# A change to a kernel

A Trainium2 kernel in Tile. Each change is traced through the code before it is run; then its result is given, and at the end why.

## The inputs

From the reference program:

~~~python
D_MODEL = 1024
BATCH = 1
SEQ = 1024
DEPTH = 1
CHUNK = 64
Q_BLOCK = 128
CONV_WIDTH = D_MODEL // 2
CONV_K = 3
DA_HEADS = 4
DA_HEAD_DIM = 64
DA_V_DIM = 2 * DA_HEAD_DIM
DA_QK_WIDTH = 2 * DA_HEADS * DA_HEAD_DIM
DA_V_WIDTH = DA_HEADS * DA_V_DIM
D_FF = 2816
ROPE_THETA = 10000.0
NORM_EPS = 1e-6
LAMBDA_STD = 0.1
IN_SPLITS = [CONV_WIDTH, CONV_WIDTH, CONV_WIDTH, DA_QK_WIDTH, DA_QK_WIDTH, DA_V_WIDTH, D_MODEL, D_MODEL]
IN_WIDTH = sum(IN_SPLITS)
kernel_name = "hybrid_conv_diffattn_macaron_block"
_drawn_inputs = setup_inputs
def setup_inputs(seed: int = 0) -> dict:
    key = jax.random.key(seed)
    ks = jax.random.split(key, 24)
    f32 = jnp.float32
    def w(k, shape, fan_in):
        return jax.random.normal(k, shape, f32) * (fan_in ** -0.5)
    def gain(k, shape):
        return 1.0 + 0.02 * jax.random.normal(k, shape, f32)
    L = DEPTH
    return {
        "x": jax.random.normal(ks[0], (BATCH, SEQ, D_MODEL), f32),
        "norm_ffn1": gain(ks[1], (L, D_MODEL)),
        "ffn1_gate": w(ks[2], (L, D_MODEL, D_FF), D_MODEL),
        "ffn1_up": w(ks[3], (L, D_MODEL, D_FF), D_MODEL),
        "ffn1_down": w(ks[4], (L, D_FF, D_MODEL), D_FF),
        "norm_mix": gain(ks[5], (L, D_MODEL)),
        "w_in": w(ks[6], (L, D_MODEL, IN_WIDTH), D_MODEL),
        "b_gate": 0.01 * jax.random.normal(ks[7], (L, 2 * D_MODEL), f32),
        "conv_w": w(ks[8], (L, CONV_K, CONV_WIDTH), CONV_K),
        "w_conv_out": w(ks[9], (L, CONV_WIDTH, D_MODEL), CONV_WIDTH),
        "lambda_q1": LAMBDA_STD * jax.random.normal(ks[10], (L, DA_HEAD_DIM), f32),
        "lambda_k1": LAMBDA_STD * jax.random.normal(ks[11], (L, DA_HEAD_DIM), f32),
        "lambda_q2": LAMBDA_STD * jax.random.normal(ks[12], (L, DA_HEAD_DIM), f32),
        "lambda_k2": LAMBDA_STD * jax.random.normal(ks[13], (L, DA_HEAD_DIM), f32),
        "subln_g": gain(ks[14], (L, DA_V_DIM)),
        "w_attn_out": w(ks[15], (L, DA_V_WIDTH, D_MODEL), DA_V_WIDTH),
        "w_o": w(ks[16], (L, D_MODEL, D_MODEL), D_MODEL),
        "norm_ffn2": gain(ks[17], (L, D_MODEL)),
        "ffn2_gate": w(ks[18], (L, D_MODEL, D_FF), D_MODEL),
        "ffn2_up": w(ks[19], (L, D_MODEL, D_FF), D_MODEL),
        "ffn2_down": w(ks[20], (L, D_FF, D_MODEL), D_FF),
        "norm_final": gain(ks[21], (D_MODEL,)),
    }
def setup_inputs(seed=0):
    import zlib
    import numpy as np
    out = dict(_drawn_inputs(seed))
    spreads = {}
    factors = {'norm_ffn1': 4.77,
     'b_gate': 26.346,
     'lambda_q1': 200.0,
     'subln_g': 41.768,
     'norm_ffn2': 21.657,
     'norm_final': 20.915,
     'lambda_q2': 43.28,
     'lambda_k2': 8.0}
    for name, (base, spread) in spreads.items():
        noise = np.random.default_rng([zlib.crc32(name.encode()), seed]).standard_normal(out[name].shape)
        drawn = base * np.exp(spread * noise) if base else spread * noise
        out[name] = __import__('jax').numpy.asarray(drawn.astype(out[name].dtype))
    for name, factor in factors.items():
        out[name] = (out[name] * factor).astype(out[name].dtype)
    return out
~~~

## The kernel

This version passes the check below. Parts that the changes do not touch are left out, as marked.

~~~python
import math
from collections import deque
from contextlib import ExitStack
import numpy as np
import concourse.bass as bass
import concourse.tile as tile
from concourse import mybir
from concourse._compat import with_exitstack
from concourse.masks import make_identity
F32 = mybir.dt.float32
F32R = mybir.dt.float32r
AF = mybir.ActivationFunctionType
ALU = mybir.AluOpType
AX = mybir.AxisListType
P = 128
SEQ = 1024
TH = 512
D = 1024
DFF = 2816
NFP = DFF // 256
NWP = 20
EPS = 1e-6
HEADS = 4
LAM_INIT = 0.8 - 0.6 * math.exp(-0.3 * 0)
NEG_BIG = -1.5e38
C_G1, C_GM, C_G2, C_GF = 0, 8, 16, 24
C_BG = 32
C_CW = 48
C_SUB = 60
C_N = 61
SCHEME = {
    1: (((0, 0, 1), (1, 1, 1)), ((0, 0, 1), (1, 1, 1)), ((0, 0, 1), (1, 1, 1))),
    2: (((1, 0, 1), (1, 1, 1)), ((0, 0, 1),), ((1, 0, 1), (1, 1, -1))),
    3: (((0, 0, 1),), ((0, 1, 1), (1, 1, -1)), ((0, 1, 1), (1, 1, 1))),
    4: (((1, 1, 1),), ((1, 0, 1), (0, 0, -1)), ((0, 0, 1), (1, 0, 1))),
    5: (((0, 0, 1), (0, 1, 1)), ((1, 1, 1),), ((0, 0, -1), (0, 1, 1))),
    6: (((1, 0, 1), (0, 0, -1)), ((0, 0, 1), (0, 1, 1)), ((1, 1, 1),)),
    7: (((0, 1, 1), (1, 1, -1)), ((1, 0, 1), (1, 1, 1)), ((0, 0, 1),)),
}
SCHEME[8] = ((), ((1, 0, 1),), ())
SCHEME[9] = ((), ((0, 1, 1),), ())
PLAIN = {(0, 0): 2, (1, 0): 8, (0, 1): 9, (1, 1): 5}
ORDER_PAIR = (2, 4, 5, 3, 1, 7, 6)
ORDER_RES = (5, 3, 1, 7, 4, 2, 6)
class Blocks:
    def __init__(self, k, nk):
        self.k, self.nk = k, nk
        self.q = [[None, None], [None, None]]
        self.made = {}
        self.left = {}
    def tiles(self, i):
        k = self.k
        if i not in self.made:
            self.made[i] = (k.t("Q", [P, self.nk, TH], F32R), k.t("Q", [P, self.nk, TH], F32R))
        hi, lo = self.made[i]
        def one(c):
            k.combo(SCHEME[i][1], lambda kk, t: self.q[kk][t][:, c, :], hi[:, c], lo[:, c], k.b_hi_act, k.b_lo_pool, "b")
        return [lambda c=c: one(c) for c in range(self.nk)]
    def plan(self, i):
        if i in self.left or i in self.made:
            return
        self.left[i] = deque()
        def first():
            self.left[i].extend(self.tiles(i))
        self.left[i].append(None)
        def step():
            l = self.left[i]
            if not l:
                return
            if l[0] is None:
                l.popleft()
                first()
            l.popleft()()
        for _ in range(self.nk):
            self.k.bg.append(step)
        self.step = step
    def get(self, i):
        if i not in self.left and i not in self.made:
            self.plan(i)
        l = self.left[i]
        if l and l[0] is None:
            l.popleft()
            l.extend(self.tiles(i))
        while l:
            l.popleft()()
        return self.made[i]
class K:
    BUFS = {"Q": 18, "A": 4, "F": 4, "C": 10, "Sa": 2, "Sb": 2}
    AHEAD = 4
    BG = 4
    HP = 400
    add_pool = 0.75
    lo_pool = 0.25
    b_lo_pool = 0.25
    b_hi_act = 0.85
    def __init__(self, ctx, tc, io):
        self.tc = tc
        self.nc = tc.nc
        self.io = io
        self.n = 0
        ep = lambda **kw: ctx.enter_context(tc.tile_pool(**kw))
        self.sb = ep(name="sb", bufs=1)
        self.psum = ep(name="psum", bufs=1, space=bass.MemoryType.PSUM)
        self.dram = ep(name="dram", bufs=1, space=bass.MemoryType.DRAM)
        self.acc = {}
        self.queue = deque()
        self.bg = deque()
        self.rot = self.na = 0
        self.half = None
    def t(self, tag, shape, dtype=F32, bufs=None):
        self.n += 1
        return self.sb.tile(shape, dtype, tag=tag, name=f"{tag}_{self.n}", bufs=bufs or self.BUFS.get(tag, 1))
    def C(self, dtype=F32):
        return self.t("C", [P, TH], dtype)
    PS_BUFS = {"ps": 2, "sc": 2, "ot": 1, "at": 1}
    def ps(self, tag="ps"):
        self.n += 1
        w = SEQ if tag == "sc" else TH
        return self.psum.tile([P, w], F32, tag=tag, name=f"{tag}_{self.n}", bufs=self.PS_BUFS[tag])
    def psd(self):
        kind = ("ps", "sc", "half", "at", "ot", "sc", "half", "ps")[self.rot % 8]
        self.rot += 1
        if kind == "half":
            return self.half
        r = self.ps(kind)
        if kind == "sc":
            self.half = r[:, TH:]
            return r[:, :TH]
        return r
    def dt(self, name, shape):
        return self.dram.tile(shape, F32, tag=name, name=name)
    def submit(self, prep, run):
        self.queue.append((run, prep()))
        if len(self.queue) > self.AHEAD:
            self.step()
    def step(self):
        run, a = self.queue.popleft()
        run(a)
    def flush(self):
        while self.queue:
            self.step()
        self.rot, self.half = 0, None
    def background(self, n=None):
        for _ in range(min(len(self.bg), n or self.BG)):
            self.bg.popleft()()
    def share(self, key, frac):
        a = self.acc.get(key, 0.0) + frac
        hit = a >= 1.0 - 1e-9
        self.acc[key] = a - 1.0 if hit else a
        return hit
    def tt(self, out, a, b, op, pool=0.0, key="tt"):
        e = self.nc.gpsimd if self.share(key, pool) else self.nc.vector
        e.tensor_tensor(out, a, b, op)
    def split(self, src, hi, lo, hi_act=1.0, lo_pool=0.0, key="s"):
        if self.share(key + "h", hi_act):
            self.nc.scalar.copy(hi, src)
        else:
            self.nc.vector.tensor_copy(hi, src)
        self.tt(lo, src, hi.bitcast(F32), ALU.subtract, lo_pool, key + "l")
    def combo(self, terms, get, hi, lo, hi_act, lo_pool, key):
        a = get(terms[0][0], terms[0][1])
        if len(terms) == 2:
            b = get(terms[1][0], terms[1][1])
            s = self.t("S" + key, [P, TH])
            n = 1
            for d in a.shape[1:]:
                n *= d
            s = s[:, :n]
            if len(a.shape) == 3:
                s = s.rearrange("p (a b) -> p a b", b=a.shape[2])
            self.tt(s, a, b, ALU.add if terms[1][2] > 0 else ALU.subtract, self.add_pool, "add")
            a = s
        self.split(a, hi, lo, hi_act, lo_pool, key)
    def make_a(self, i, get, nk):
        self.na += 1
        o = self.t("AF"[self.na % 2], [P, 2, nk, P], F32R)
        self.combo(SCHEME[i][0], get, o[:, 0], o[:, 1], 1.0, self.lo_pool, "a")
        return o
    def mm3(self, ps, a, b, nk):
        hi, lo = b
        mm = self.nc.tensor.matmul
        for k in range(nk):
            mm(ps, a[:, 0, k], hi[:, k], start=k == 0, stop=False)
            mm(ps, a[:, 0, k], lo[:, k], start=False, stop=False)
            mm(ps, a[:, 1, k], hi[:, k], start=False, stop=k == nk - 1)
    def load_raw(self, src):
        r = self.t("Q", [P, 2, 8, P])
        self.nc.sync.dma_start(r, src)
        return r
    def pair_jobs(self, raw, B, done, order=ORDER_PAIR):
        nc = self.nc
        left, C = {}, {}
        for i in order:
            for (o, t, s) in SCHEME[i][2]:
                left[o, t] = left.get((o, t), 0) + 1
        def job(n, i):
            def prep():
                return self.make_a(i, lambda o, k: raw[:, o, 4 * k : 4 * k + 4, :], 4)
            def run(a):
                b = B.get(i)
                ps = self.psd()
                self.mm3(ps, a, b, 4)
                if n + 1 < len(order):
                    B.plan(order[n + 1])
                self.background()
                for (o, t, s) in SCHEME[i][2]:
                    if (o, t) not in C:
                        C[o, t] = self.C()
                        if s > 0:
                            nc.scalar.copy(C[o, t], ps)
                        else:
                            nc.scalar.mul(C[o, t], ps, -1.0)
                    else:
                        nc.vector.tensor_tensor(C[o, t], C[o, t], ps, ALU.add if s > 0 else ALU.subtract)
                    left[o, t] -= 1
                    if left[o, t] == 0:
                        done(o, t, C[o, t])
            return prep, run
        return [job(n, i) for n, i in enumerate(order)]
    def plain_jobs(self, raws, B, dones):
        made, acc = {}, {}
        def job(x, o, t, n, kk):
            def prep():
                if t == 0:
                    self.na += 1
                    a = made[x, o, kk] = self.t("AF"[self.na % 2], [P, 2, 4, P], F32R)
                    self.split(raws[x][:, o, 4 * kk : 4 * kk + 4, :], a[:, 0], a[:, 1], 1.0, self.lo_pool, "a")
                return made[x, o, kk]
            def run(a):
                hi, lo = B.get(PLAIN[kk, t])
                if n == 0:
                    acc[x, o, t] = self.psd()
                ps = acc[x, o, t]
                mm = self.nc.tensor.matmul
                for q in range(4):
                    mm(ps, a[:, 0, q], hi[:, q], start=n == q == 0, stop=False)
                    mm(ps, a[:, 0, q], lo[:, q], start=False, stop=False)
                    mm(ps, a[:, 1, q], hi[:, q], start=False, stop=n == 1 and q == 3)
                self.background()
                if n == 1:
# ... lines 241 to 245 left out
    def two(self, a, b, first):
        if first:
            return [a[0], b[0], a[1], b[1]] + a[2:] + b[2:]
        return [x for ab in zip(a, b) for x in ab]
    def res_chunk(self, B, Wq, h, nk, scale, done=None, pre=None):
# ... lines 251 to 255 left out
        def job(n, i, j):
            def prep():
                if n == 0 and j == 0:
                    B.get(i)
                if j == 0 and n + 1 < 7:
                    B.plan(ORDER_RES[n + 1])
                return self.make_a(i, lambda o, k: Wq[o][k][:, :nk, j * P : (j + 1) * P], nk)
            def run(a):
                b = B.get(i)
                ps = self.psd()
                self.mm3(ps, a, b, nk)
                self.background(2 if done is None else None)
                for (o, t, s) in SCHEME[i][2]:
                    hs = h[o][t][:, j, :]
                    nc.vector.scalar_tensor_tensor(hs, ps, scale * s, hs, ALU.mult, ALU.add)
                    if done is not None and last[o, t] == i:
                        done(o, t, j)
            return prep, run
        for n, i in enumerate(ORDER_RES):
            if n == 4 and pre is not None:
                pre()
            for j in range(4):
                self.submit(*job(n, i, j))
    def rstd(self, ps, n, width, light=False):
        nc = self.nc
        y = self.C()[:, :width]
        v = self.C()[:, :width]
        nc.scalar.activation(y, ps, AF.Abs_reciprocal_sqrt, bias=self.eps, scale=1.0 / n)
        nc.vector.tensor_scalar(v, ps, 0.5 / n, 0.5 * EPS, ALU.mult, ALU.add)
        a = self.C()[:, :width]
        if light:
            nc.scalar.activation(a, y, AF.Square)
            nc.gpsimd.tensor_tensor(v, a, v, ALU.mult)
        else:
            nc.vector.tensor_tensor(a, y, y, ALU.mult)
            nc.vector.tensor_tensor(v, a, v, ALU.mult)
        nc.vector.scalar_tensor_tensor(a, v, -1.5, y, ALU.add, ALU.mult)
        return a
    def setup(self):
        nc = self.nc
        self.cst = self.t("cst", [P, C_N])
        nc.sync.dma_start(self.cst, self.io["consts"])
        self.ones = self.t("ones", [P, P])
        nc.vector.memset(self.ones, 1.0)
        self.eps = self.t("eps", [P, 1])
        nc.vector.memset(self.eps, EPS)
        self.ng = self.t("ng", [P, 32])
        nc.vector.tensor_scalar(self.ng, self.cst[:, 0:32], -1.0, None, ALU.mult)
    def ffn_loads(self, wg, wu):
        return [self.load_raw(wg[0]), self.load_raw(wu[0])]
    def ffn_in(self, raws, B, wg, wu, gd, j0=0):
        nc = self.nc
        for j in range(j0, NFP):
            rg, ru = raws
            G = {}
            def gate_done(o, t, c, G=G):
                G[o, t] = c
                nc.scalar.activation(c, c, AF.Silu)
            def up_done(o, t, c, G=G, j=j):
                g = G[o, t]
                self.tt(g, g, c, ALU.mult, 0.75, "gu")
                nc.sync.dma_start(gd[o][t][:, j, :], g)
            if j == 0:
                jobs = self.plain_jobs((rg, ru), B, (gate_done, up_done))
            else:
                jobs = self.two(self.pair_jobs(rg, B, gate_done), self.pair_jobs(ru, B, up_done), False)
            for n, (p, r) in enumerate(jobs):
                if n == 2 and j + 1 < NFP:
                    raws = [self.load_raw(wg[j + 1]), self.load_raw(wu[j + 1])]
                self.submit(p, r)
    OUT = 0.25, 0.25, 0.75, 0.85
    CH = ((0, 3), (3, 7), (7, 11))
    def ffn_out(self, hsrc, gd, wd, done, pre=None):
# ... lines 329 to 332 left out
        for c, (j0, j1) in enumerate(self.CH):
            nk = j1 - j0
            B = Blocks(self, nk)
# ... lines 336 to 349 left out
            if c == len(self.CH) - 1:
                done.h = h
                self.res_chunk(B, Wq, h, nk, 0.5, done, pre)
            else:
                self.res_chunk(B, Wq, h, nk, 0.5)
        self.lo_pool, self.b_lo_pool, self.add_pool, self.b_hi_act = normal
    def load_h(self, src):
        h = [[None, None], [None, None]]
        for t in range(2):
            for o in range(2):
                h[o][t] = self.t("Q", [P, 4, TH])
                self.nc.sync.dma_start(h[o][t], src[o][t])
        return h
class Finish:
    def __init__(self, k, gcol, spill):
        self.k, self.gcol, self.spill = k, gcol, spill
        self.h = None
        self.st, self.cnt = {}, {0: 0, 1: 0}
        self.B = Blocks(k, 4)
    def __call__(self, o, t, j):
        k, nc = self.k, self.k.nc
        src = self.h[o][t][:, j, :]
        sq = k.C()
        nc.scalar.activation(sq, src, AF.Square)
        if t not in self.st:
            self.st[t] = sq
        else:
            k.tt(self.st[t], self.st[t], sq, ALU.add)
        if self.B.q[o][t] is None:
            self.B.q[o][t] = k.t("Q", [P, 4, TH])
        c = self.gcol + 4 * o + j
        nc.scalar.activation(self.B.q[o][t][:, j, :], src, AF.Copy, scale=k.ng[:, c : c + 1])
        if self.spill is not None and j == 3:
            nc.sync.dma_start(self.spill[o][t], self.h[o][t])
        self.cnt[t] += 1
        if self.cnt[t] == 8:
            k.bg.append(lambda: self.scale(t))
            for a in range(2):
                for b in range(4):
                    k.bg.append(lambda a=a, b=b: self.apply(t, a, b))
            self.after(t)
    def scale(self, t):
        k = self.k
        ps = k.psd()
        with k.tc.high_priority(offset=k.HP):
            k.nc.tensor.matmul(ps, k.ones, self.st[t], start=True, stop=True)
            self.r = k.rstd(ps, D, TH)
    def apply(self, t, a, b):
        u = self.B.q[a][t][:, b, :]
        with self.k.tc.high_priority(offset=self.k.HP):
            self.k.tt(u, u, self.r, ALU.mult, 0.35, "u")
    def after(self, t):
        for i in (2, 8) if t == 0 else (5, 9):
            self.B.plan(i)
class Start:
    def __init__(self, k, x, wg, wu, gd):
        nc = k.nc
        self.k, self.gd = k, gd
        self.h = [[None, None], [None, None]]
        raws = [k.t("Q", [P, 2, 8, P]) for _ in range(2)]
        self.st, self.r, self.s, self.A, self.acc, self.G = {}, {}, {}, {}, {}, {}
        self.B = Blocks(k, 4)
        self.B.q = self.h
        dma = nc.sync.dma_start
        for kk in range(2):
            q = slice(4 * kk, 4 * kk + 4)
            h = self.h[kk][0] = k.t("Q", [P, 4, TH])
            dma(h[:, 0:2], x[kk][0][:, 0:2])
            dma(raws[0][:, 0, q], wg[:, 0, q])
            dma(h[:, 2:4], x[kk][0][:, 2:4])
            dma(raws[0][:, 1, q], wg[:, 1, q])
            for o in range(2):
                dma(raws[1][:, o, q], wu[:, o, q])
            self.s[kk, 0] = k.t("Q", [P, 4, TH], F32R), k.t("Q", [P, 4, TH], F32R)
        for kk in range(2):
            self.h[kk][1] = k.t("Q", [P, 4, TH])
            dma(self.h[kk][1], x[kk][1])
            self.s[kk, 1] = k.t("Q", [P, 4, TH], F32R), k.t("Q", [P, 4, TH], F32R)
        self.raws = raws
    WARM = 20
    def gain(self, o, j, neg=False):
        c = C_G1 + 4 * o + j
        return (self.k.ng if neg else self.k.cst)[:, c : c + 1]
    def operand(self, o, t, js):
        nc = self.k.nc
        hi, lo = self.s[o, t]
        for j in js:
            src = self.h[o][t][:, j]
            nc.scalar.activation(hi[:, j], src, AF.Copy, scale=self.gain(o, j))
            nc.vector.scalar_tensor_tensor(lo[:, j], src, self.gain(o, j), hi[:, j].bitcast(F32), ALU.mult, ALU.subtract)
    def squares(self, o, t, pool):
        k, nc = self.k, self.k.nc
        for j in range(4):
            sq = k.C()
            nc.scalar.activation(sq, self.h[o][t][:, j], AF.Square)
            if t not in self.st:
                self.st[t] = sq
            else:
                k.tt(self.st[t], self.st[t], sq, ALU.add, pool, "st")
    def norm(self, t):
        k, nc = self.k, self.k.nc
        ps = k.psd()
        nc.tensor.matmul(ps, k.ones, self.st[t], start=True, stop=True)
        self.r[t] = k.rstd(ps, D, TH)
    def apply(self, t, o):
        for j in range(4):
            u = self.h[o][t][:, j]
            self.k.nc.vector.scalar_tensor_tensor(u, u, self.gain(o, j, True), self.r[t], ALU.mult, ALU.mult)
    def weights(self, x, o, kk):
        k = self.k
        k.na += 1
        a = self.A[x, o, kk] = k.t("AF"[k.na % 2], [P, 2, 4, P], F32R)
        k.split(self.raws[x][:, o, 4 * kk : 4 * kk + 4, :], a[:, 0], a[:, 1], 1.0, 0.5, "pa")
    def mm(self, x, o, t, kk):
        k = self.k
        if kk == 0:
            self.acc[x, o] = k.psd()
        ps, a, (hi, lo) = self.acc[x, o], self.A[x, o, kk], self.s[kk, t]
        for q in range(4):
            for n, (y, z) in enumerate(((0, hi), (0, lo), (1, hi))):
                k.nc.tensor.matmul(ps, a[:, y, q], z[:, q], start=kk == q == n == 0, stop=kk == 1 and q == 3 and n == 2)
    def ev(self, x, o, t):
        k, nc = self.k, self.k.nc
        c = k.C()
        nc.vector.scalar_tensor_tensor(c, self.acc.pop((x, o)), -1.0, self.r[t], ALU.mult, ALU.mult)
        if x == 0:
            nc.scalar.activation(c, c, AF.Silu)
            self.G[o, t] = c
        else:
            g = self.G[o, t]
            k.tt(g, g, c, ALU.mult, 1.0, "gu")
            nc.sync.dma_start(self.gd[o][t][:, 0, :], g)
    def run(self, load):
        k = self.k
        XO = [(0, 0), (0, 1), (1, 0), (1, 1)]
        B = self.B.get
        warm = k.psd()
        for _ in range(self.WARM):
            k.nc.tensor.matmul(warm[:, :P], k.ones, k.ones, start=True, stop=True)
        self.operand(0, 0, (0, 1))
        self.weights(0, 0, 0)
        self.operand(0, 0, (2, 3))
        self.mm(0, 0, 0, 0)
        for x, o in XO[1:]:
            self.weights(x, o, 0)
            self.mm(x, o, 0, 0)
        self.squares(0, 0, 0.25)
        self.operand(1, 0, range(4))
        for o in range(2):
            self.weights(0, o, 1)
        self.mm(0, 0, 0, 1)
        self.squares(1, 0, 0.0)
        for o in range(2):
            self.weights(1, o, 1)
        self.operand(0, 1, range(4))
        self.squares(0, 1, 0.25)
        self.norm(0)
        self.mm(0, 1, 0, 1)
        self.operand(1, 1, range(4))
        self.squares(1, 1, 0.25)
        raws = load()
        self.mm(1, 0, 0, 1)
        self.ev(0, 0, 0)
        self.ev(0, 1, 0)
        self.mm(1, 1, 0, 1)
        self.ev(1, 0, 0)
        self.ev(1, 1, 0)
        for x, o in XO[:2]:
            self.mm(x, o, 1, 0)
        self.apply(0, 0)
        self.norm(1)
        for x, o in XO[2:]:
            self.mm(x, o, 1, 0)
        B(2)
        self.apply(0, 1)
        self.mm(*XO[0], 1, 1)
        B(4)
        for x, o in XO[1:]:
            self.mm(x, o, 1, 1)
        self.apply(1, 1)
        for x, o in XO:
            self.ev(x, o, 1)
        self.apply(1, 0)
        self.B.plan(5)
        return raws
class FinishMix(Finish):
    def __init__(self, k, gcol, spill):
        super().__init__(k, gcol, spill)
        self.ud = {x: k.dt(f"ud{x[0]}{x[1]}", [P, 4, TH]) for x in ((0, 1), (1, 0))}
    def apply(self, t, a, b):
        super().apply(t, a, b)
        if a != t:
            self.k.nc.sync.dma_start(self.ud[a, t][:, b, :], self.B.q[a][t][:, b, :])
class FinishOut(Finish):
    def apply(self, t, a, b):
        super().apply(t, a, b)
        self.k.nc.sync.dma_start(self.k.io["out"][a, t, :, b, :], self.B.q[a][t][:, b, :])
    def after(self, t):
        pass
class Mixer:
    def __init__(self, k):
        self.k = k
        d = k.dt
        self.qk = {(w, p): d(f"qk{w}{p}", [4, 64, SEQ]) for w in "qk" for p in range(2)}
        self.vd = [d(f"vd{h}", [P, SEQ]) for h in range(HEADS)]
        self.yd = [[d(f"yd{a}{t}", [P, 2, TH]) for t in range(2)] for a in range(2)]
        self.od = [[d(f"od{a}{t}", [P, 2, TH]) for t in range(2)] for a in range(2)]
        self.gd = [[d(f"gd{w}{j}", [P, 4, TH]) for j in range(4)] for w in range(2)]
        self.zd = [d(f"zd{j}", [P, SEQ]) for j in range(4)]
    def constants(self):
        k, nc = self.k, self.k.nc
        self.ident = k.t("ident", [P, P])
        make_identity(nc, self.ident)
        mm = k.C()
        nc.gpsimd.memset(mm[:, 0:192], 0.0)
        nc.gpsimd.memset(mm[0:1, 0:64], 1.0)
        nc.gpsimd.memset(mm[0:1, 128:192], NEG_BIG)
        self.mask = k.t("msk", [P, 192], F32R)
        nc.vector.tensor_copy(self.mask, mm[:, 0:192])
# ... lines 569 to 581 left out
    def rope_done(self, which, p):
        k, nc = self.k, self.k.nc
        X = {}
# ... lines 585 to 603 left out
    def v_done(self, p):
        def done(o, t, c):
            self.k.nc.sync.dma_start(self.vd[2 * p + o][:, t * TH : (t + 1) * TH], c)
        return done
    def conv_done(self, j):
        k, nc = self.k, self.k.nc
        X, Z = {}, {}
# ... lines 611 to 628 left out
    def bg_done(self, jp):
        k, nc = self.k, self.k.nc
        def done(o, t, c):
            zc = k.C()
            nc.sync.dma_start(zc, self.zd[2 * jp + o][:, t * TH : (t + 1) * TH])
            k.tt(c, c, zc, ALU.mult, 1.0, "bg")
            nc.sync.dma_start(self.yd[jp][t][:, o, :], c)
        return done
    def gate_bias(self, w, j, o):
        c = C_BG + 8 * w + j + 4 * o
        return self.k.cst[:, c : c + 1]
    def gate_done(self, w, j):
        k, nc = self.k, self.k.nc
        def done(o, t, c):
            if w == 0:
                nc.scalar.activation(c, c, AF.Sigmoid, bias=self.gate_bias(w, j, o))
            nc.sync.dma_start(self.gd[w][j][:, 2 * o + t, :], c)
        return done
    PAIRS = ([("k", 0), ("q", 0), ("v", 0), ("k", 1), ("q", 1), ("v", 1)]
             + [("c", 0), ("c", 1), ("b", 0), ("c", 2), ("c", 3), ("b", 1)]
             + [("g", 0, j) for j in range(4)] + [("g", 1, j) for j in range(4)])
    def loads(self):
        k = self.k
        r = [k.load_raw(k.io["w_in"][0]), k.load_raw(k.io["w_in"][1])]
        self.cs = k.t("Q", [P, 2, SEQ])
        k.nc.sync.dma_start(self.cs, k.io["rope"])
        return r
    def done(self, idx):
        pr = self.PAIRS[idx]
        return {"k": lambda: self.rope_done("k", pr[1]), "q": lambda: self.rope_done("q", pr[1]),
                "v": lambda: self.v_done(pr[1]), "c": lambda: self.conv_done(pr[1]),
                "b": lambda: self.bg_done(pr[1]), "g": lambda: self.gate_done(pr[1], pr[2])}[pr[0]]()
    def head(self, h):
# ... lines 662 to 666 left out
        for s in range(2):
            kds = []
            for a in range(2):
                kd = k.C()
                for r in range(2):
                    nc.sync.dma_start(kd[64 * r : 64 * r + 64, :], self.qk["k", p][c0 + s][:, a * TH : (a + 1) * TH])
                kds.append(kd)
            yield
            for a, kd in enumerate(kds):
# ... lines 676 to 680 left out
        for a in range(2):
            vraws.append(k.C())
            nc.sync.dma_start(vraws[a], self.vd[h][:, a * TH : (a + 1) * TH])
        yield
        for a, vraw in enumerate(vraws):
            tp = k.ps("at")
            for b in range(4):
                nc.tensor.transpose(tp[:, b * P : (b + 1) * P], vraw[:, b * P : (b + 1) * P], self.ident)
            src = tp.rearrange("p (b n) -> p b n", n=P)
            k.split(src, v[:, 0, 4 * a : 4 * a + 4], v[:, 1, 4 * a : 4 * a + 4], 1.0, 0.0, "v")
            yield
    def load_q(self, h, qp):
        k, nc = self.k, self.k.nc
        p, c0 = h // 2, 2 * (h % 2)
        qraw = k.t("C", [P, 2, 256])
        for r in range(2):
            nc.sync.dma_start(qraw[64 * r : 64 * r + 64], self.qk["q", p][c0 : c0 + 2, :, qp * 256 : (qp + 1) * 256].rearrange("s f n -> f s n"))
        qs = self.qs[h, qp] = k.t("A", [P, 2, 2, 256], F32R)
        yield
        nc.scalar.copy(qs[:, 0], qraw)
        nc.gpsimd.tensor_tensor(qs[:, 1], qraw, qs[:, 0].bitcast(F32), ALU.subtract)
    def score(self, h, qp, qb, s):
        k, nc = self.k, self.k.nc
        qs, kst = self.qs[h, qp], self.kv[h][0]
        n = (2 * qp + qb + 1) * P
        sc = k.ps("sc")
        for a in range(0, n, TH):
            w = min(TH, n - a)
            for hl in range(2):
                nc.tensor.matmul(sc[:, a : a + w], qs[:, hl, s, qb * P : (qb + 1) * P], kst[:, s, a : a + w],
                                 start=hl == 0, stop=hl == 1 and a + w < n)
        nc.tensor.matmul(sc[:, n - 64 : n], self.mask[:, 0:128], self.mask[:, 128:192], start=False, stop=True)
        self.sc[h, qp, qb, s] = sc[:, :n]
    def peak(self, h, qp, qb, s):
        k, nc = self.k, self.k.nc
        sc = self.sc[h, qp, qb, s]
        if s == 0:
            self.e[h, qp, qb] = k.t("Q", [P, 2, SEQ]), k.t("sm", [P, 8], bufs=4)
        sm = self.e[h, qp, qb][1]
        nc.vector.tensor_reduce(sm[:, s : s + 1], sc, AX.X, ALU.max)
    def expo(self, h, qp, qb, s):
        k, nc = self.k, self.k.nc
        sc = self.sc.pop((h, qp, qb, s))
        e, sm = self.e[h, qp, qb]
        nc.scalar.mul(sm[:, 2 + s : 3 + s], sm[:, s : s + 1], -0.125)
        nc.scalar.activation(e[:, s, : sc.shape[1]], sc, AF.Exp, bias=sm[:, 2 + s : 3 + s], scale=0.125, accum_out=sm[:, 4 + s : 5 + s])
    def combine(self, h, qp, qb):
        k, nc = self.k, self.k.nc
        e, sm = self.e[h, qp, qb]
        n = (2 * qp + qb + 1) * P
        nc.vector.reciprocal(sm[:, 6:8], sm[:, 4:6])
        nc.vector.tensor_tensor(sm[:, 7:8], sm[:, 7:8], self.nlam, ALU.mult)
        nc.gpsimd.tensor_scalar(e[:, 0, :n], e[:, 0, :n], sm[:, 6:7], 1.0, ALU.mult, ALU.mult)
        nc.vector.scalar_tensor_tensor(e[:, 0, :n], e[:, 1, :n], sm[:, 7:8], e[:, 0, :n], ALU.mult, ALU.add)
    def turn(self, h, qp, i):
        k, nc = self.k, self.k.nc
        if i > qp:
            return
        tp = k.ps("at").rearrange("p (b q n) -> p b q n", b=2, q=2)
        for b in range(2):
            for qb in range(2):
                if not (i == qp and b == 1 and qb == 0):
                    e = self.e[h, qp, qb][0]
                    nc.tensor.transpose(tp[:, b, qb], e[:, 0, (2 * i + b) * P : (2 * i + b + 1) * P], self.ident)
        self.tp[h, qp, i] = tp
    def turned(self, h, qp, i):
# ... lines 747 to 749 left out
        tp = self.tp.pop((h, qp, i))
        at = self.at[h, qp, i] = k.t("A", [P, 2, 2, 2, P], F32R)
        if i == qp:
            for b in range(2):
                k.split(tp[:, b, b:], at[:, 0, b, b:], at[:, 1, b, b:], 1.0, 0.0, "at")
            for qb in range(2):
                self.e.pop((h, qp, qb))
        else:
            k.split(tp, at[:, 0], at[:, 1], 1.0, 0.0, "at")
    def av(self, h, qp, i):
        k, nc = self.k, self.k.nc
        if i > qp:
            return
        at = self.at.pop((h, qp, i))
        v = self.kv[h][1]
        if i == 0:
            self.ot[h, qp] = k.ps("ot")[:, :256]
        ot = self.ot[h, qp]
        for b in range(2):
            f = 1 if i == qp and b == 1 else 0
            for m, (x, y) in enumerate(((0, 0), (0, 1), (1, 0))):
                nc.tensor.matmul(ot[:, f * P :], v[:, x, 2 * i + b], at[:, y, b, f:].rearrange("p q n -> p (q n)"),
                                 start=i == 0 and b == 0 and m == 0, stop=i == qp and b == 1 and m == 2)
    def result(self, h, qp):
        k, nc = self.k, self.k.nc
        osb = k.C()[:, :256]
        nc.scalar.activation(osb, self.ot.pop((h, qp)), AF.Copy)
        q0 = (qp % 2) * 256
        nc.sync.dma_start(self.od[h // 2][qp // 2][:, h % 2, q0 : q0 + 256], osb)
    def attend(self, fill, late):
        self.tp, self.at, self.ot = {}, {}, {}
        units = [(h, qp) for h in range(HEADS) for qp in (range(4) if h % 2 == 0 else range(3, -1, -1))]
        for _ in self.head(0):
            pass
# ... lines 784 to 788 left out
        for n in range(len(units) + 2):
            u = units[n] if n < len(units) else None
            p = units[n - 1] if 0 < n <= len(units) else None
            on = lambda f, x, *a: f(*x, *a) if x is not None else None
            ql = self.load_q(*units[n + 1]) if n + 1 < len(units) else empty
            if n % 4 == 1 and n // 4 + 1 < HEADS:
                nxt = self.head(n // 4 + 1)
            next(nxt, None)
# ... lines 797 to 819 left out
            on(self.expo, u, 1, 0)
            if p is not None and p[1] > 0:
                self.av(*p, 0)
            fill()
# ... lines 824 to 829 left out
            on(self.expo, u, 1, 1)
            if p is not None and p[1] > 1:
                self.av(*p, 1)
            fill()
            on(self.turn, p, 3)
            on(self.turned, p, 3)
            if p is not None and p[1] > 2:
                self.av(*p, 2)
            on(self.combine, u, 1)
# ... lines 839 to 842 left out
    def plain(self, idxs, f):
        k, nc = self.k, self.k.nc
        H = {(0, 0): f.B.get(2), (1, 1): f.B.get(5)}
# ... lines 846 to 854 left out
        def weights(i, o):
            if i not in raw:
                raw[i] = k.load_raw(k.io["w_in"][i])
            r = []
            for kk in range(2):
                a = k.t("F", [P, 2, 4, P], F32R)
                k.split(raw[i][:, o, 4 * kk : 4 * kk + 4, :], a[:, 0], a[:, 1], 1.0, 0.5, "pw")
                r.append(a)
            return r
        ws = weights(*todo[0])
        yield
        late = None
        for n, (i, o) in enumerate(todo):
            a = ws
            _, w, j = self.PAIRS[i]
            for t in range(2):
                ps = k.ps()
                c = 0
                for kk in range(2) if t == 0 else (1, 0):
                    hi, lo = H[kk, t]
                    for q in range(4):
                        for x, y in ((0, hi), (0, lo), (1, hi)):
                            nc.tensor.matmul(ps, a[kk][:, x, q], y[:, q], start=c == 0, stop=c == 23)
                            c += 1
                        if q == 1 and late is not None:
                            late()
                            late = None
                        if q % 2:
                            yield
                def late(ps=ps, o=o, t=t, w=w, j=j):
                    g = k.C()
                    nc.scalar.copy(g, ps)
                    nc.sync.dma_start(self.gd[w][j][:, 2 * o + t, :], g)
                if t == 0 and n + 1 < len(todo):
                    ws = weights(*todo[n + 1])
                if t == 1 and o == 0 and i + 1 in idxs:
                    raw[i + 1] = k.load_raw(k.io["w_in"][i + 1])
        late()
    def split_y(self, src):
        k = self.k
        r = k.t("Q", [P, 2, 2, TH], F32R)
        for j in range(2):
            k.split(src[:, j], r[:, 0, j], r[:, 1, j], 0.7, 0.4, "y")
        return r
    def merge(self, w, yq, wsrc, m):
        k, nc = self.k, self.k.nc
        def weights(j, o):
            raw = k.t("C", [P, 4, P])
            nc.sync.dma_start(raw, wsrc[j][:, o])
            a = k.t("F", [P, 2, 4, P], F32R)
            k.split(raw, a[:, 0], a[:, 1], 1.0, 0.5, "ma")
            return a
        def gates(j, o, t):
            g = k.C()
            nc.sync.dma_start(g, self.gd[w][j][:, 2 * o + t, :])
            if w == 1:
                nc.scalar.activation(g, g, AF.Sigmoid, bias=self.gate_bias(w, j, o))
            return g
        todo = [(j, o) for j in range(4) for o in range(2)]
        G = 2
        ws = {x: weights(*x) for x in todo[:G]}
        for n in range(0, len(todo), G):
            for t in range(2):
                for i, (j, o) in enumerate(todo[n : n + G]):
                    g = gates(j, o, t)
                    a = ws[j, o] if t == 0 else ws.pop((j, o))
                    ps = k.ps()
                    c = 0
                    for kk in range(4):
                        if c == 6:
                            yield
                        b = yq[kk // 2][t]
                        for x, y in ((0, 0), (0, 1), (1, 0)):
                            nc.tensor.matmul(ps, a[:, x, kk], b[:, y, kk % 2], start=c == 0, stop=c == 11)
                            c += 1
                    if t == 1 and n + G < len(todo):
                        ws[todo[n + G + i]] = weights(*todo[n + G + i])
                    ms = m[o][t][:, j]
                    if w == 0:
                        nc.scalar.copy(ms, ps)
                        nc.gpsimd.tensor_tensor(ms, ms, g, ALU.mult)
                    else:
                        nc.vector.tensor_tensor(g, ps, g, ALU.mult)
                        k.tt(ms, ms, g, ALU.add, 0.5, "ms")
                    yield
    NPLAIN = 4
    def run(self, raws, f, load_h, done, pre):
        k, nc, io = self.k, self.k.nc, self.k.io
        B = f.B
        self.kv, self.qs, self.e, self.sc = {}, {}, {}, {}
        raws = list(raws)
        ns = NWP - self.NPLAIN
        def project(jobs):
            for n, (p, r) in enumerate(jobs):
                if n == 2 and len(raws) < ns:
                    raws.append(k.load_raw(io["w_in"][len(raws)]))
                k.submit(p, r)
        project(k.plain_jobs(raws[:2], B, [self.done(0), self.done(1)]))
        for idx in range(2, ns):
            project(k.pair_jobs(raws[idx], B, self.done(idx)))
        k.flush()
        ET = mybir.EngineType
        with k.tc.manual_schedule(engines={ET.PE, ET.DVE, ET.Activation, ET.Pool}):
            m = [[k.t("Q", [P, 4, TH]) for t in range(2)] for a_ in range(2)]
            yq = [[None, None], [None, None]]
            def values():
                for t in range(2):
                    for a in range(2):
                        yq[a][t] = k.t("Q", [P, 2, 2, TH], F32R)
                        y = [k.C(), k.C()]
                        for j in range(2):
                            nc.sync.dma_start(y[j], self.yd[a][t][:, j])
                        yield
                        for j in range(2):
                            k.split(y[j], yq[a][t][:, 0, j], yq[a][t][:, 1, j], 1.0, 1.0, "y")
            oq = [[None, None], [None, None]]
            def normed():
                for t in (1, 0):
                    ys, pss = {}, {}
                    for a in range(2):
                        oq[a][t] = k.t("Q", [P, 2, 2, TH], F32R)
                        for j in range(2):
                            ys[a, j] = k.C()
                            nc.sync.dma_start(ys[a, j], self.od[a][t][:, j])
                    yield
                    for x, y in ys.items():
                        sq = k.C()
                        nc.scalar.activation(sq, y, AF.Square)
                        pss[x] = k.psd()
                        nc.tensor.matmul(pss[x], k.ones, sq, start=True, stop=True)
                        yield
                    for (a, j), y in ys.items():
                        r = k.rstd(pss[a, j], P, TH, True)
                        nc.vector.scalar_tensor_tensor(y, y, self.gsub, r, ALU.mult, ALU.mult)
                        k.split(y, oq[a][t][:, 0, j], oq[a][t][:, 1, j], 1.0, 0.0, "oq")
                        yield
            def filling():
                yield from self.plain(range(ns, NWP), f)
                for _ in late:
                    pass
                yield from self.merge(0, yq, io["w_conv_out"], m)
            late = values()
            fill = filling()
            next(fill)
            self.attend(lambda: next(fill, None), late)
        k.rot, k.half = 0, None
        for _ in normed():
            next(fill, None)
            next(fill, None)
        for _ in fill:
            pass
        for _ in self.merge(1, oq, io["w_attn_out"], m):
            pass
        W = [[None, None], [None, None]]
        for o in range(2):
            for kk in range(2):
                W[o][kk] = k.t("Q", [P, 4, TH])
                nc.sync.dma_start(W[o][kk], io["w_o"][kk, o])
        done.h = load_h()
        Bm = Blocks(k, 4)
        Bm.q = m
        k.res_chunk(Bm, W, done.h, 4, 1.0, done, pre)
@with_exitstack
def block_kernel(ctx, tc, io):
    k = K(ctx, tc, io)
    quads = lambda name: [[k.dt(f"{name}{o}{t}", [P, 4, TH]) for t in range(2)] for o in range(2)]
    gquads = lambda name: [[k.dt(f"{name}{o}{t}", [P, NFP, TH]) for t in range(2)] for o in range(2)]
    h1d, h2d = quads("h1d"), quads("h2d")
    g1d, g2d = gquads("g1d"), gquads("g2d")
    xq = [[io["x"][o, t] for t in range(2)] for o in range(2)]
    raws = {}
    k.setup()
    ET = mybir.EngineType
    with tc.manual_schedule(engines={ET.PE, ET.DVE, ET.Activation, ET.Pool}):
        f = Start(k, xq, io["ffn1_gate"][0], io["ffn1_up"][0], g1d)
        r = f.run(lambda: [k.load_raw(io[n][1]) for n in ("ffn1_gate", "ffn1_up")])
    k.ffn_in(r, f.B, io["ffn1_gate"], io["ffn1_up"], g1d, 1)
    f = FinishMix(k, C_GM, h1d)
    mix = Mixer(k)
    mix.constants()
    k.ffn_out(xq, g1d, io["ffn1_down"], f, lambda: raws.update(m=mix.loads()))
    f2 = Finish(k, C_G2, h2d)
    mix.run(raws["m"], f, lambda: k.load_h(h1d), f2,
            lambda: raws.update(f2=k.ffn_loads(io["ffn2_gate"], io["ffn2_up"])))
    k.ffn_in(raws["f2"], f2.B, io["ffn2_gate"], io["ffn2_up"], g2d)
    f = FinishOut(k, C_GF, None)
    k.ffn_out(h2d, g2d, io["ffn2_down"], f)
    k.flush()
    k.background(100)
def _pairs(w, cols):
    kt = w.shape[0] // P
    a = w.reshape(kt, P, -1, P)[:, :, cols]
    a = a.reshape(kt, P, len(cols) // 2, 2, P)
    return np.ascontiguousarray(a.transpose(2, 1, 3, 0, 4))
def _quads(w):
    kt = w.shape[0] // P
    a = w.reshape(2, kt // 2, P, 2, TH)
    return np.ascontiguousarray(a.transpose(0, 3, 2, 1, 4))
def _cols(v):
    return v.reshape(-1, P).T
def _rope():
    p = (10000.0 ** (np.arange(0, 64, 2) / 64.0)).astype(np.float32)
    inv = np.float32(1.0) / p
    ang = (np.arange(SEQ, dtype=np.float32)[:, None] * inv[None, :]).astype(np.float64)
    cos, sin = np.cos(ang).astype(np.float32), np.sin(ang).astype(np.float32)
    return np.stack([np.tile(cos.T, (4, 1)), np.tile(sin.T, (4, 1))], axis=1)
def _w_in(w):
    c = {"xc": 0, "bg": 512, "cg": 1024, "q": 1536, "k": 2048, "v": 2560, "gc": 3072, "ga": 4096}
    tiles = []
    for kind, *r in Mixer.PAIRS:
        if kind in "kq":
            for half in range(2):
                tiles.append(np.concatenate([c[kind] + (4 * r[0] + i) * 64 + 32 * half + np.arange(32) for i in range(4)]))
        elif kind == "v":
            tiles += [c["v"] + (2 * r[0] + o) * P + np.arange(P) for o in range(2)]
        elif kind == "c":
            tiles += [c[n] + r[0] * P + np.arange(P) for n in ("xc", "cg")]
        elif kind == "b":
            tiles += [c["bg"] + (2 * r[0] + o) * P + np.arange(P) for o in range(2)]
        else:
            tiles += [c["gc" if r[0] == 0 else "ga"] + (r[1] + 4 * o) * P + np.arange(P) for o in range(2)]
    return _pairs(w[:, np.concatenate(tiles)], list(range(2 * NWP)))
def kernel(**inputs):
    import concourse.bacc as bacc
    from concourse.bass_utils import run_bass_kernel_spmd
    i = {n: np.asarray(a) for n, a in inputs.items()}
    seq = list(range(DFF // P))
    far = [0, 4, 1, 5, 2, 6, 3, 7]
    def down(w):
        return _quads(w.reshape(NFP, 2, P, D).transpose(1, 0, 2, 3).reshape(DFF, D))
# ... lines 1085 to 1107 left out
    io = {n: nc.dram_tensor(f"in_{n}", a.shape, F32, kind="ExternalInput").ap() for n, a in arrays.items()}
    io["out"] = nc.dram_tensor("out_0", (2, 2, P, 4, TH), F32, kind="ExternalOutput").ap()
    with tile.TileContext(nc, schedule_with_timeline_sim=True) as tc:
        block_kernel(tc, io)
    r = run_bass_kernel_spmd(nc, [{f"in_{n}": a for n, a in arrays.items()}], core_ids=[0])
# ... lines 1113 to 1116 left out
~~~

## The check

Each version is built for the chip and then run in the instruction-level simulator with its race detector on. The run must end, and the outputs must be finite and agree with the reference within bounds. A version can fail by a data race, a semaphore race, a deadlock, NaN or inf, wrong values, a read of memory that it has not written, or a refusal by the build. The simulator fills memory that was never written with NaN and refuses most reads of bytes that still belong to an earlier tile. Tile gives a tile its slot at its first write; tiles of one tag take their slots in the order in which the code first writes them, while other ready work may be reordered; a deadlock over slots is found when the kernel is built.

## Change 1, to the kernel above

~~~diff
--- before.py
+++ after.py
@@ -106,7 +106,7 @@
         self.queue = deque()
         self.bg = deque()
         self.rot = self.na = 0
-        self.half = None
+        self.halves = deque()
     def t(self, tag, shape, dtype=F32, bufs=None):
         self.n += 1
         return self.sb.tile(shape, dtype, tag=tag, name=f"{tag}_{self.n}", bufs=bufs or self.BUFS.get(tag, 1))
@@ -118,13 +118,13 @@
         w = SEQ if tag == "sc" else TH
         return self.psum.tile([P, w], F32, tag=tag, name=f"{tag}_{self.n}", bufs=self.PS_BUFS[tag])
     def psd(self):
-        kind = ("ps", "sc", "half", "at", "ot", "sc", "half", "ps")[self.rot % 8]
+        kind = ("sc", "ps", "sc", "at", "half", "ot", "half", "ps")[self.rot % 8]
         self.rot += 1
         if kind == "half":
-            return self.half
+            return self.halves.popleft()
         r = self.ps(kind)
         if kind == "sc":
-            self.half = r[:, TH:]
+            self.halves.append(r[:, TH:])
             return r[:, :TH]
         return r
     def dt(self, name, shape):
@@ -139,7 +139,7 @@
     def flush(self):
         while self.queue:
             self.step()
-        self.rot, self.half = 0, None
+        self.rot, self.halves = 0, deque()
     def background(self, n=None):
         for _ in range(min(len(self.bg), n or self.BG)):
             self.bg.popleft()()
@@ -448,7 +448,7 @@
                 k.tt(self.st[t], self.st[t], sq, ALU.add, pool, "st")
     def norm(self, t):
         k, nc = self.k, self.k.nc
-        ps = k.psd()
+        ps = self.sc[1][:, :TH] if t == 0 else k.ps()
         nc.tensor.matmul(ps, k.ones, self.st[t], start=True, stop=True)
         self.r[t] = k.rstd(ps, D, TH)
     def apply(self, t, o):
@@ -463,7 +463,10 @@
     def mm(self, x, o, t, kk):
         k = self.k
         if kk == 0:
-            self.acc[x, o] = k.psd()
+            if t == 1 and x == 0:
+                self.acc[x, o] = self.sc[1 - o][:, TH:]
+            else:
+                self.acc[x, o] = k.ps({(0, 1, 0): "at", (0, 1, 1): "ot", (1, 1, 1): "at"}.get((t, x, o), "ps"))
         ps, a, (hi, lo) = self.acc[x, o], self.A[x, o, kk], self.s[kk, t]
         for q in range(4):
             for n, (y, z) in enumerate(((0, hi), (0, lo), (1, hi))):
@@ -483,9 +486,9 @@
         k = self.k
         XO = [(0, 0), (0, 1), (1, 0), (1, 1)]
         B = self.B.get
-        warm = k.psd()
+        self.sc = [k.ps("sc"), k.ps("sc")]
         for _ in range(self.WARM):
-            k.nc.tensor.matmul(warm[:, :P], k.ones, k.ones, start=True, stop=True)
+            k.nc.tensor.matmul(self.sc[0][:, :P], k.ones, k.ones, start=True, stop=True)
         self.operand(0, 0, (0, 1))
         self.weights(0, 0, 0)
         self.operand(0, 0, (2, 3))
@@ -997,7 +1000,7 @@
             fill = filling()
             next(fill)
             self.attend(lambda: next(fill, None), late)
-        k.rot, k.half = 0, None
+        k.rot, k.halves = 0, deque()
         for _ in normed():
             next(fill, None)
             next(fill, None)
~~~

### Trace

1. The diff, hunk by hunk.
- `__init__`: `self.half` becomes the deque `self.halves`.
- `psd`: the kinds become sc, ps, sc, at, half, ot, half, ps. An sc tile appends its upper 512 columns, and "half" pops the oldest.
- `flush`: empties the deque and sets `rot` to 0.
- `Start.norm`: t=0 uses `self.sc[1][:, :TH]`, t=1 uses `k.ps()`.
- `Start.mm`: accumulators come from fixed tags, or from upper halves `self.sc[1 - o][:, TH:]` for t=1, x=0.
- `Start.run`: creates two sc tiles and warms on `self.sc[0][:, :P]`.
- `Mixer.run`: the reset after `attend` uses the deque.

2. PSUM space and bank geometry. `PS_BUFS` is untouched: ps 2×1 bank, sc 2×2, ot 1, at 1, which is 8 banks of 2 KiB. An sc tile is 1024 fp32 = 4096 bytes, so column 512 begins the second bank. The Trainium skill's PSUM page says a `first_mm` clears bits over the whole 2 KiB bank it writes and only that bank. A start in a lower half therefore cannot clear the bits of a sum in the upper half.

3. Can `popleft` meet an empty deque or the wrong half? Call it A for the tile of rot 0 and B for that of rot 2. Rot 0 appends A's upper half and rot 2 appends B's. Rot 4 pops A's, rot 6 pops B's, and rot 8 starts with an empty deque. The two resets set `rot` and `halves` together, so the pairing survives. `Start` now never calls `psd`, so `ffn_in` with `j0=1` begins at rot 0 with an empty deque. The eight calls of one period name eight distinct banks.

4. Start.run, t=0, in its manual order.
- `self.sc = [k.ps("sc"), k.ps("sc")]`: tile A is first written by the warm matmuls, tile B by `norm(0)`, in creation order.
- (0,0) takes ps slot 1, (0,1) ps slot 2, (1,0) at, (1,1) ot. All four are live until `ev`.
- `norm(0)` writes B's lower bank, which no accumulator holds. `rstd` reads that bank.
- `ev(0,0,0)` and `ev(0,1,0)` free both ps slots, and the two `ev` calls with x=1 free at and ot. All four are written before any t=1 `mm`, and `self.acc.pop((x, o))` empties the keys before they are set again.

5. Start.run, t=1. (0,0) writes B's upper bank and (0,1) writes A's upper bank, each with its own start matmul. `norm(1)` calls `k.ps()` while both ps slots are freed by earlier DVE reads. `mm(1,0,1,0)` takes the other ps slot. `mm(1,1,1,0)` takes at, freed by `ev(1,0,0)`. Does PE order close a circle? Every PSUM slot wait in this stretch points to a DVE or ScalarE instruction earlier in the code, whose inputs are matmuls earlier still. No wait points forward, so the manual order can complete.

6. Does anything read an unwritten part of these tiles? The warm columns are never read. `rstd(ps, D, TH)` reads 512 columns that one matmul with `start=True, stop=True` wrote. `ev` reads a bank that 24 matmuls filled. The start expression `kk == q == n == 0` is unchanged and applies to the bank chosen at kk == 0. B's lower bank may be read by ScalarE or VectorE while PE writes its upper bank, but those are different banks and raise no collision.

7. The new reuse distance. An sc slot taken at rot 0 has its second half used at rot 4, so reuse at rot 8 comes four calls after the half, where formerly the two uses were adjacent. In `pair_jobs` and `res_chunk` each sum is read inside its own `run`; at most a `scale` call comes between. When rot 8 asks for the slot, the readers of rots 0 and 4 are all earlier in the code. The distance does no harm there.

8. `plain_jobs` holds sums across jobs (its job order is left out). The four (x,o) sums of one t held together are the shape that `made` and the AF tags suggest. Four consecutive calls never contain both a half and the sc four places on. Could `scale(1)` stretch that to five? The last `res_chunk` job, i=6 and j=3, completes `cnt[1]`, so `scale(1)` runs in the background of about the first plain job.

9. The rotation at that job. For the mixer: 10 pairs × 14 = 140 calls, three chunks × 28 = 84, and one `scale(0)` make 225, which is 1 mod 8, if no omitted line flushes. Sums and scale then take ps, scale on sc B, at, half A, ot for t=0, and half B, ps, sc, ps for t=1. The reused sc A needs rots 0 and 4, both finished with t=0. With a flush before `ffn_out` the count is 85, or 5 mod 8. For ffn2: 8 calls in `normed`, 28, and 1 give 37, also 5 mod 8. That gives ot, scale on half, ps, sc, ps, then sc, at, half, ot. The sc at rot 10 needs the half of `scale` at rot 6, read by its own `rstd`. Both ps tiles fit two slots.

10. Should the scale fall one job later, does the outcome change? From 5 mod 8, sums at ot, half, scale on ps, then sc, ps are still distinct, and the sc tile needs only rots 0 and 4. From 1 mod 8 it is ps, sc, scale on at, half, ot. Neither holds a half while asking for its slot again, and these stretches lie outside `manual_schedule`, so ready sums may go first.

11. `normed` after the reset. t=1 takes sc A, ps, sc B, at; t=0 takes half A, ot, half B, ps. The `merge` generator takes `k.ps()` between them. One normed ps stays live over about four merge jobs, leaving the second slot for merge to cycle through. The second set's ps is its last, as formerly. `rstd` for the first held ps comes one entry later, but its matmul and inputs do not depend on merge sums. Both halves are popped by rot 8, so `res_chunk` starts clean.

12. The end: `k.flush()` resets, then `k.background(100)` runs the last `scale`, which gets an sc tile at rot 0. Earlier sc tiles have all readers earlier in the code. The dropped halves are only Python views. Whether an omitted line still names `half` cannot be told.

13. Operands: matmuls still write fp32 spans of one bank, and ScalarE and VectorE read them. GpSimd receives only SBUF tiles, since `split` on PSUM sources is untouched and `rstd`'s light branch multiplies SBUF tiles.

14. Weighing. No fault is met on the printed lines. The riskiest new access is the sc tile at rot 8 reusing a slot whose upper half was handed out at rot 4. It is closed by `self.halves.popleft()` in period order together with sums that are read before the slot is asked for again. The forecast is that this version passes, the residue of doubt lying in slot waits around `plain_jobs` and `normed`.

Verdict before the run: it passes the check (chance of passing: 85 in 100).

### Result

The version passed the check.

## Why change 1 passed

A near version deadlocked:

~~~text
DeadlockException: Deadlock detected!
Tile sc_63_419 (needed by I-420, InstMatmult from kernel.py::470) is waiting for a slot of tag 'sc' of pool 'psum' (bufs=2); all of that tag's slots are held by sc_23_165, sc_58_396.
Tile Sa_111_688 (needed by I-689, InstTensorTensor from kernel.py::153) is waiting for a slot of tag 'Sa' of pool 'sb' (bufs=2); all of that tag's slots are held by Sa_101_649, Sa_90_578.
Tile A_89_577 (needed by I-580, InstTensorCopy from kernel.py::156) is waiting for a slot of tag 'A' of pool 'sb' (bufs=4); all of that tag's slots are held by A_26_194, A_32_231, A_38_261, A_83_552.
[cut]
~~~

From that version to this one:

~~~diff
--- before.py
+++ after.py
@@ -449,5 +449,5 @@
     def norm(self, t):
         k, nc = self.k, self.k.nc
-        ps = k.psd()
+        ps = self.sc[1][:, :TH] if t == 0 else k.ps()
         nc.tensor.matmul(ps, k.ones, self.st[t], start=True, stop=True)
         self.r[t] = k.rstd(ps, D, TH)
@@ -464,5 +464,8 @@
         k = self.k
         if kk == 0:
-            self.acc[x, o] = k.psd()
+            if t == 1 and x == 0:
+                self.acc[x, o] = self.sc[1 - o][:, TH:]
+            else:
+                self.acc[x, o] = k.ps({(0, 1, 0): "at", (0, 1, 1): "ot", (1, 1, 1): "at"}.get((t, x, o), "ps"))
         ps, a, (hi, lo) = self.acc[x, o], self.A[x, o, kk], self.s[kk, t]
         for q in range(4):
@@ -484,7 +487,7 @@
         XO = [(0, 0), (0, 1), (1, 0), (1, 1)]
         B = self.B.get
-        warm = k.psd()
+        self.sc = [k.ps("sc"), k.ps("sc")]
         for _ in range(self.WARM):
-            k.nc.tensor.matmul(warm[:, :P], k.ones, k.ones, start=True, stop=True)
+            k.nc.tensor.matmul(self.sc[0][:, :P], k.ones, k.ones, start=True, stop=True)
         self.operand(0, 0, (0, 1))
         self.weights(0, 0, 0)
~~~

The fragile place is `Start`, whose sums stay open while PE follows the hand-written order. The near version drew them from `k.psd()` with the new rotation. Counting `self.n` gives these names:
- `sc_23` is the t=0 sum (0,1). Its upper half went to the t=1 sum (0,0).
- `sc_58` is `norm(1)`.
- `sc_63` is the t=1 sum (1,1).

I-420, the first write of `sc_63`, needs a slot. `sc_23` is freed only after `ev(0,0,1)`, whose `mm(0,0,1,1)` stands behind I-420 on PE. `sc_58` had its upper half queued for call 12, the second pair job of `ffn_in`; that this kept it held is likely, since the message names only the holder. The `Sa` and `A` waits are likely knock-on.

The passing code makes two sc tiles in `Start`: `self.sc = [k.ps("sc"), k.ps("sc")]`. The t=1, x=0 sums take `self.sc[1 - o][:, TH:]`, and `norm(1)` and the last two sums take ps, ps and at, all freed by earlier `ev` reads. No third sc slot is asked for, and `psd` starts fresh in `ffn_in`. The deciding rule, that a tile holds its slot until all its accessors are done, is consistent with the message.

On a chip. No chip run of this version is shown, and a pass in the simulator leaves that open.

The trace in hindsight. Steps 4 and 5 decided it: the tags of the t=0 sums, then "No wait points forward", which holds on recount for both ps slots, at, and the two upper halves. Recounted: eight banks, 24 matmuls per sum, 225 calls or 1 mod 8, 85 and 37 calls or 5 mod 8, four merge jobs over the held ps. Steps 8 to 10 rest on the left-out job order of `plain_jobs`, and step 9 counts the mixer's start both with and without a flush in an omitted line; step 12 leaves open an omitted line naming `half`. The pass settles those for the build and the simulator. The trace did not ask what `psd` would have done inside `Start`, which is where the near version stopped.

To carry over. When a rotation hands out the second half of a PSUM tile later than the first, list for each new tile of that tag that finds no free slot the last user of both halves of every holder, and check that at least one holder can be released without waiting for the requesting matmul or for work behind it in a manually scheduled PE order.
